# A change to a kernel

A Trainium2 kernel in raw Bass. Each change is traced through the code before it is run; then its result is given, and at the end why.

## The inputs

From the reference program:

~~~python
D_MODEL = 1024
BATCH = 1
SEQ = 512
DEPTH = 1
PLE_DIM = 256
MLA_HEADS = 4
QK_NOPE_DIM = 128
QK_ROPE_DIM = 64
QK_HEAD_DIM = QK_NOPE_DIM + QK_ROPE_DIM
V_HEAD_DIM = 128
Q_LORA_RANK = 256
KV_LORA_RANK = 128
ROPE_THETA = 10000.0
MLA_WIDTH = MLA_HEADS * V_HEAD_DIM
Q_BLOCK = 128
MLSTM_HEADS = 4
MLSTM_HEAD_DIM = 128
MLSTM_WIDTH = MLSTM_HEADS * MLSTM_HEAD_DIM
CONV_WIDTH = 4
CHUNK = 64
D_MIX = MLA_WIDTH + MLSTM_WIDTH
IN_SIZES = (Q_LORA_RANK, KV_LORA_RANK, QK_ROPE_DIM, MLSTM_WIDTH, MLSTM_WIDTH, MLSTM_WIDTH, MLSTM_WIDTH, MLSTM_HEADS, MLSTM_HEADS)
D_IN = sum(IN_SIZES)
D_FF = ((8 * D_MODEL + 3 * 256 - 1) // (3 * 256)) * 256
EPS = 1e-6
DIFF_HEADS = 4
DIFF_HEAD_DIM = 64
DIFF_WIDTH = DIFF_HEADS * 2 * DIFF_HEAD_DIM
FOX_HEADS = 8
FOX_HEAD_DIM = 64
FOX_WIDTH = FOX_HEADS * FOX_HEAD_DIM
MIX_WIDTH = DIFF_WIDTH + FOX_WIDTH
IN_COLS = 3 * DIFF_WIDTH + 3 * FOX_WIDTH + FOX_HEADS
D_FF_2 = 4 * D_MODEL
N_BUCKETS = 32
MAX_DISTANCE = 128
NEG = -1e30
def setup_inputs(seed=0):
    out = dict(first_inputs(seed))
    for name, value in second_inputs(seed + 1).items():
        if name != "x":
            out[name + "_2"] = value
    return out
def setup_inputs(seed=0):
    import zlib
    import numpy as np
    out = dict(_drawn_inputs(seed))
    spreads = {}
    factors = {'q_norm': 4.841,
     'kv_norm': 2.756,
     'conv_b': 14.835,
     'gate_bias_i': 200.0,
     'b_f_2': 48.032,
     'lam_q1_2': 200.0,
     'lam_k1_2': 4.229,
     'lam_q2_2': 120.336,
     'lam_k2_2': 21.592,
     'subln_g_2': 2.743,
     'mlstm_norm': 5.226}
    for name, (base, spread) in spreads.items():
        noise = np.random.default_rng([zlib.crc32(name.encode()), seed]).standard_normal(out[name].shape)
        drawn = base * np.exp(spread * noise) if base else spread * noise
        out[name] = __import__('jax').numpy.asarray(drawn.astype(out[name].dtype))
    for name, factor in factors.items():
        out[name] = (out[name] * factor).astype(out[name].dtype)
    return out
~~~

## The kernel

This version passes the check below. Parts that the changes do not touch are left out, as marked.

~~~python
import math
from contextlib import ExitStack
import numpy as np
import concourse.bass as bass
from concourse import mybir
F32 = mybir.dt.float32
F32R = mybir.dt.float32r
I32 = mybir.dt.int32
ALU = mybir.AluOpType
ACT = mybir.ActivationFunctionType
AXIS_X = mybir.AxisListType.X
P = 128
S = 512
ST = S // P
# ... lines 15 to 19 left out
ML_H, ML_D, ML_W, TAPS = 4, 128, 512, 4
# ... lines 21 to 45 left out
CONV = [f"m{c}{h}" for h in range(ML_H) for c in "qk"]
DENSE = [f"m{c}{h}" for h in range(ML_H) for c in "qko"[:2 + (h < 2)]] + ["mo2", "mo3"]
PHASES = [("mv", 4), ("rg", 1), ("cq0", 1), ("cq1", 1), ("ckv", 1)] + [(key, 1) for key in DENSE] + [
          ("exp0", 1), ("exp1", 1), ("exp2", 1), ("out1", KD), ("glu_rest", 2 * KF1 - 4), ("down1", 3 * KD), ("proj", 2), ("ple", KD),
          ("dq0", 1), ("dk0", 1), ("dv", 4), ("dq1", 1), ("dk1", 1), ("dq2", 1), ("dk2", 1), ("dq3", 1), ("dk3", 1),
          ("fq0", 1), ("fk0", 1), ("gates2", 1), ("fq1", 1), ("fk1", 1), ("fv", 4),
          ("fq2", 1), ("fk2", 1), ("fq3", 1), ("fk3", 1), ("out2a", KD // 2), ("out2b", KD // 2),
          ("up_0_rest", HALF2 - 4), ("down_0", 2 * KD), ("up_1", HALF2), ("down_1", 2 * KD)]
GROUP = 4
SLAB0, NSLABS = {}, 0
for _name, _n in PHASES:
    SLAB0[_name] = NSLABS
# ... lines 58 to 79 left out
NORM_NO, SQ0, ADD0, RSTD0 = {}, {}, {}, {}
_sq = _add = NRSTD = 0
for _n, (_name, _t, _a) in enumerate(NORMS):
    NORM_NO[_name], SQ0[_name], ADD0[_name] = _n, _sq, _add
# ... lines 84 to 101 left out
SPLITS = ([f"mv{t}" for t in range(ST)] + ["kpe0", "kpe1"] + CONV[0:2] + ["cq0", "cq1", "ckv"] + CONV[2:]
          + ["qpe0"] + [f"v{t}" for t in range(ST)] + ["kn0", "qn0", "kn1", "qn1", "qpe1", "kn2", "kn3", "qn2", "qn3"] + ["p0", "p1"]
          + ["dq0", "dk0"] + [f"bias{h}" for h in range(4)] + [f"dv{t}" for t in range(ST)]
          + ["dq1", "dk1", "dq2", "dk2", "dq3", "dk3", "fq0", "fk0", "fq1", "fk1"]
          + ["ncum"] + [f"fv{t}" for t in range(ST)] + ["fq2", "fk2", "fq3", "fk3"])
SPLIT_NO = {name: n for n, name in enumerate(SPLITS)}
ATTN = ["ml", "mla", "df", "fx"]
PASSES = {"first": ("ml", "mla"), "df": ("df",), "fx": ("fx",)}
HEADS = {"ml": ML_H, "mla": MLA_H, "df": DF_H, "fx": FX_H}
PER_UNIT = {"ml": (1, 1), "mla": (1, 1), "df": (2, 2), "fx": (1, 1)}
# ... lines 112 to 124 left out
EXPANSIONS = {0: "qpe0", 1: "qpe1", 3: "v0", 5: "v1", 7: "v2", 8: "v3", 10: "kn0", 11: "qn0", 13: "kn1", 14: "qn1",
              16: "qpe2", 17: "qpe3", 19: "kn2", 20: "kn3", 21: "qn2", 23: "qn3"}
EXPANDED = list(EXPANSIONS.values())
EXPANSION_SLAB = {key: ("exp0", "exp1", "exp2")[(key in ("kn0", "kn1", "kn2", "kn3", "qn0", "qn1")) + 2 * (key in ("qpe2", "qpe3", "qn2", "qn3"))]
                  for key in EXPANDED}
EXPANSION_BLOCK = {"qpe0": 0, "qpe1": 2, "v0": 4, "v1": 4, "v2": 4, "v3": 4, "kn0": 0, "kn1": 1, "kn2": 2, "kn3": 3, "qn0": 4, "qn1": 6,
                   "qpe2": 0, "qpe3": 2, "qn2": 4, "qn3": 6}
LAST_EXPANSION = ("v3", "kn3", "qn3")
ML_STAT, ML_SPREAD = 24, 26
GATE_TANH = {4: 2, 10: 3}
FILLS = {"first": ({step: (key, 0, KD) for step, key in EXPANSIONS.items()}
                   | {ML_STAT: ("mlstat", 0, KD)} | {ML_SPREAD + h: (f"mlnorm{h}", 0, KD) for h in range(ML_H)}
                   | {32: ("out1_0", 4, 6), 33: ("out1_0", 6, 8), 34: ("out1_1", 4, 6), 35: ("out1_1", 6, 8)}),
         "df": (halves("dk1", 0, 1) | halves("dq2", 2, 3) | halves("dk2", 4, 5) | halves("dq3", 6, 7) | halves("dk3", 8, 9)
# ... lines 139 to 145 stand in the diff
def fill_begun(a, step):
    f = FILLS[a].get(step)
    return f[0] if f and f[1] == 0 else None
def fill_ended(a, step):
    f = FILLS[a].get(step)
    return f[0] if f and f[2] == (KD // 2 if f[0][:2] == "oa" else KD) else None
PROJECTED = ["dq0", "dk0", "dq1", "dk1", "dq2", "dk2", "dq3", "dk3", "fq0", "fk0", "fq1", "fk1", "fq2", "fk2", "fq3", "fk3"]
SCORE0, EXP0, UNIT0, HEAD0 = {}, {}, {}, {}
_s = _e = _u = _h = 0
for _name in ATTN:
    SCORE0[_name], EXP0[_name], UNIT0[_name], HEAD0[_name] = _s, _e, _u, _h
# ... lines 157 to 166 left out
DF_SPREAD_BANKS = (0, 1, 5, 7)
CONVERT_AHEAD = {1: 7, 2: 8, 3: 9, 5: 10, 7: 11, 9: 12}
CONVERT_BEFORE = {1: 7, 2: 8, 4: 9, 6: 10, 8: 11, 10: 12}
PAIR_START, PAIR_COLS = (0, 3 * P), 11 * P
MIX_HI, MIX_LO, SET = 0, 8, 16
QH, QL, KH, KL, VH, VL, BIAS = (SET + n for n in (0, 4, 8, 12, 16, 20, 12))
A_QPE, A_KPE_H, A_KPE_L = (SET + 25, SET + 29, SET + 8, SET + 12), SET + 27, SET + 28
# ... lines 174 to 180 stand in the diff
HALF = P // 2
def df_tiles(h):
    first = SET + 6 * (h % 2)
    return {"q": (first, first + 1), "k": (first + 2, first + 3), "low": (first + 4, first + 5)}
FX_TILES = [{"q": (40, 41), "one": (42, 43), "k": (44, 45), "low": (12, 13)},
            {"q": (16, 17), "one": (18, 19), "k": (20, 21), "low": (14, 15)},
            {"q": (22, 23), "one": (24, 25), "k": (26, 27), "low": (28, 29)},
            {"q": (40, 41), "one": (42, 43), "k": (44, 45), "low": (30, 31)}]
def head_rows(j):
    return slice(j * HALF, (j + 1) * HALF)
def operand_tiles(key):
    h = int(key[2])
    return (df_tiles(h) if key[0] == "d" else FX_TILES[h])[key[1]]
def low_tiles(key):
# ... lines 195 to 201 stand in the diff
def at(n, it, per):
    return it * per + n
def at_head(a, step, lag):
    first = 0
    for other in PASSES[a] if a in PASSES else PASSES["first"]:
        if other == a:
            break
# ... lines 209 to 213 left out
def plan_psum(sem):
    uses, freed = {}, {}
    def use(key, bank, full, free, turns=1, step=0):
        uses[key] = (bank, freed.get(bank), full)
        freed[bank] = (free[0], free[1] + (turns - 1) * step)
    def slab(name, n=0):
        return (sem.slab_used, SLAB0[name] + n + 1)
    def split(name):
        return (sem.operand_lo, SPLIT_NO[name] + 1)
# ... lines 223 to 226 left out
    def fill(key):
        own = SECOND_FILL_BANK if key in SECOND_FILLS else STAT_BANK
# ... lines 229 to 234 left out
        elif key in EXPANDED:
            n = EXPANDED.index(key)
            filled = slab(EXPANSION_SLAB[key]) if key in LAST_EXPANSION else (sem.expanded, sum(k not in LAST_EXPANSION for k in EXPANDED[:n + 1]))
            use(key, own, filled, (sem.rope_read, 2 + int(key[3])) if key[:3] == "qpe" else split(key))
# ... lines 239 to 242 left out
            filled = (sem.spread_ready, NORM_NO["ml"] + 1) if h == ML_H - 1 else (sem.ml_spread, h + 1)
# ... lines 244 to 246 left out
    def attention(g):
        for step in range(units_of(g) + LAG_TAIL[g]):
            if fill_begun(g, step) and fill_begun(g, step) not in SECOND_FILLS:
                fill(fill_begun(g, step))
        for v in range(units_of(g)):
            a, u = unit_at(g, v)
            per, _ = PER_UNIT[a]
            for j in range(per):
                n = SCORE0[a] + per * u + j
                free = (sem.gated, u + 1) if a == "ml" else (sem.exp_done, EXP0[a] + PER_UNIT[a][1] * u + j + 1)
# ... lines 257 to 259 left out
            if u % ST == ST - 1:
                n = HEAD0[a] + u // ST
                free = {"ml": (sem.ml_kept, u // ST + 1), "df": (sem.ctx_read, u // ST + 1),
                        "fx": (sem.ctx_summed, u // ST + 1) if u // ST < FX_H - 1 else (sem.mix_lo, FX_SPLIT[FX_H - 1] + 1)}
                use(("ctx", a, u // ST), CTX_BANKS[a][u // ST % len(CTX_BANKS[a])], (sem.ctx_ready, (UNIT0[a] + u + 1) // 2), free.get(a, (sem.mix_lo, n + 1)))
    def second_fills(g):
        for step in range(units_of(g) + LAG_TAIL[g]):
            if fill_begun(g, step) in SECOND_FILLS:
                fill(fill_begun(g, step))
    for t in range(ST):
        use(f"mv{t}", t, slab("mv", 3), split(f"mv{t}"))
# ... lines 271 to 275 left out
    for n, name in enumerate(DENSE):
# ... lines 277 to 279 left out
        taken = (sem.gate_in, int(name[2]) + 1) if name[1] == "o" else (sem.conv_in, CONV.index(name) + 1)
# ... lines 281 to 296 left out
        use(("first", "glu", i), i, (sem.group_done, 1), glu_free(i))
# ... lines 298 to 312 left out
    for t in range(ST):
        use(f"dv{t}", t, slab("dv", 3), split(f"dv{t}"))
# ... lines 315 to 317 left out
    for t in range(ST):
        use(f"fv{t}", (2, 6, 3, 4)[t], slab("fv", 3), split(f"fv{t}"))
# ... lines 320 to 337 left out
                use(("first", "up", i), (0, 1, 4, 5)[i], (sem.group_done, 2), (sem.relu_done, i + 1))
# ... lines 339 to 351 left out
    return uses
class Semaphores:
    def __init__(self, new):
        self.slab_hi = new("slab_hi")
        self.slab_lo = new("slab_lo")
# ... lines 357 to 367 left out
        self.sq_done = new("sq_done")
# ... lines 369 to 393 left out
        self.operand_lo = new("operand_lo")
        self.out_gate = new("out_gate")
# ... lines 396 to 398 left out
        self.exp_done = new("exp_done")
# ... lines 400 to 404 left out
        self.ctx_ready = new("ctx_ready")
# ... lines 406 to 410 left out
        self.ml_kept = new("ml_kept")
# ... lines 412 to 468 left out
def build(nc, xT, pT_in, pos_in, cols_in, square_in, onehot_in, relb_in, stream, out):
    scratch = nc.dram_tensor("bias_rows", [DF_H, S], F32, kind="Internal").ap()
    decay_rows = nc.dram_tensor("decay_rows", [ML_H, S], F32, kind="Internal").ap()
    with ExitStack() as ctx:
        def sb(name, shape, dt):
            return ctx.enter_context(nc.sbuf_tensor(name, shape, dt))
# ... lines 475 to 480 left out
        early = nc.alloc_sbuf_tensor_at("early", [P, SET, S], F32, offset=arena_at + -arena_at % 32)
# ... lines 482 to 502 left out
        bank = [ctx.enter_context(nc.psum_tensor(f"bank{n}", [P, S], F32)) for n in range(8)]
# ... lines 504 to 511 left out
        sem = Semaphores(lambda name: ctx.enter_context(nc.semaphore(name)))
        uses = plan_psum(sem)
        aside_loaded = [ctx.enter_context(nc.semaphore(f"aside_loaded{n}")) for n in range(GROUP)]
        slab_loaded = [ctx.enter_context(nc.semaphore(f"slab_loaded{n}")) for n in range(2)]
        key_twice = [ctx.enter_context(nc.semaphore(f"key_twice{h}")) for h in range(DF_H)]
        fox_query_set = [ctx.enter_context(nc.semaphore(f"fox_query_set{p}")) for p in range(FX_H // 2)]
        fox_key_set = [ctx.enter_context(nc.semaphore(f"fox_key_set{p}")) for p in range(FX_H // 2)]
        fox_rows_set = [ctx.enter_context(nc.semaphore(f"fox_rows_set{h}")) for h in range(FX_H)]
        decay_loaded = [ctx.enter_context(nc.semaphore(f"decay_loaded{h}")) for h in range(ML_H)]
        x_loaded = [ctx.enter_context(nc.semaphore(f"x_loaded{k}")) for k in range(KD)]
        def full(eng, key, it=0, step=0):
            b, _, (filled, value) = uses[key]
            eng.wait_ge(filled, at(value, it, step))
            return bank[b]
# ... lines 526 to 558 left out
        def decays(h):
            n = DECAYS[h]
            return early[:, n] if n < SET else arena[:, n].bitcast(F32)
# ... lines 562 to 581 left out
        block = ctx.enter_context(nc.Block())
        @block.sync
        def _(sp):
# ... lines 585 to 600 left out
            def twice(h):
                sp.wait_ge(sem.operand_lo, SPLIT_NO[f"dk{h}"] + 1)
# ... lines 603 to 606 left out
            def fox_query(p):
                sp.wait_ge(sem.operand_hi, SPLIT_NO[f"fq{p}"] + 1)
# ... lines 609 to 611 left out
            def fox_key(p):
                sp.wait_ge(sem.operand_hi, SPLIT_NO[f"fk{p}"] + 1)
# ... lines 614 to 616 left out
            def fox_rows():
                sp.wait_ge(sem.operand_lo, SPLIT_NO["ncum"] + 1)
# ... lines 619 to 663 left out
        def _(pool):
# ... lines 665 to 667 left out
            def sum_of_squares(name):
                for k in range(1, KD):
                    pool.wait_ge(sem.sq_done, SQ0[name] + k + 1)
# ... lines 671 to 675 left out
            pool.wait_ge(sem.r_done, 1)
            pool.dma_start(decay_rows, tiles[0:ML_H, PROB]).then_inc(sem.decay_stored, 16)
            pool.wait_ge(sem.decay_stored, 16)
            pool.wait_ge(sem.operand_lo, SPLIT_NO["ckv"] + 1)
            pool.wait_ge(sem.stat_ready, NORM_NO["ckv"] + 1)
            for h in range(ML_H):
                pool.dma_start(decays(h), decay_rows[h].partition_broadcast(P)).then_inc(decay_loaded[h], 16)
# ... lines 683 to 690 stand in the diff
            pool.dma_start(scratch, bias_rows).then_inc(sem.bias_stored, 16)
            pool.wait_ge(sem.bias_stored, 16)
            for h in GATE_TANH.values():
                pool.wait_ge(sem.out_tanh, h - 1)
                nc.gpsimd.tensor_scalar(t(MO + h), t(MO + h), 1.0, 0.5, ALU.add, ALU.mult).then_inc(sem.out_gate, 1)
            pool.wait_ge(sem.hidden_scaled, KF1)
            for k in range(2):
# ... lines 698 to 703 left out
            def picked(p):
                pool.wait_ge(sem.operand_hi, SPLIT_NO[f"fq{p}"] + 1)
# ... lines 706 to 717 left out
        def _(pe):
            def claim(key):
                b, before, _ = uses[key]
                if before:
                    pe.wait_ge(*before)
                return bank[b]
# ... lines 724 to 746 left out
            def first_of_all(key):
# ... lines 748 to 754 left out
                for i in range(ST):
                    pe.matmul(bank[uses[f"{key}{i}"][0]][:, :], x_hi[i], lo, start=False, stop=False)
                pe.wait_ge(sem.u_lo, 1)
                for i in range(ST):
                    pe.matmul(bank[uses[f"{key}{i}"][0]][:, :], x_lo[i], hi, start=False, stop=False)
            def tokens(key, name, fresh=None, norm=None):
                for n in range(KD // 2):
# ... lines 762 to 764 left out
                    for k in (2 * n, 2 * n + 1):
# ... lines 766 to 769 left out
                        for i in range(ST):
                            o = claim(f"{key}{i}") if k == 0 else bank[uses[f"{key}{i}"][0]]
# ... lines 772 to 777 left out
            def group(keys, name, r):
                for n in range(KD // 2):
                    slot = arrived(name, n)
                    for k in (2 * n, 2 * n + 1):
                        u_ready(r, k)
                        for i, key in enumerate(keys):
                            o = claim(key) if k == 0 else bank[uses[key][0]]
                            last = three(o[:, :], slab(0, slot, (k % 2) * GROUP + i), gate_u(k), k == 0, k == KD - 1)
                    last.then_inc(sem.slab_used, 1)
            def group_by_parts(keys, name, r, between):
                for c, part_ in enumerate(PARTS):
                    for k in range(KD):
# ... lines 790 to 793 left out
                        for i, key in enumerate(keys):
                            o = claim(key) if c == 0 and k == 0 else bank[uses[key][0]]
# ... lines 796 to 803 left out
            def stat(name):
                o = claim(("stat", name))
                if name == "cq":
                    pe.wait_ge(sem.sq_done, SQ0[name] + 2)
# ... lines 808 to 815 left out
                if "post" in name or not ADDS[name]:
                    pe.wait_ge(sem.sq_done, SQ0[name] + SQUARES[name])
# ... lines 818 to 830 left out
            def projection(key, first=0, end=KD):
                if first == 0:
                    claim(key)
                slot, o = arrived(key), bank[uses[key][0]]
# ... lines 835 to 838 left out
            def fx_fill(key, first, end):
# ... lines 840 to 847 left out
                o, slot = bank[uses[key][0]], arrived("out2a", m // 2)
# ... lines 849 to 867 left out
            def attention(g, score, values, fill=projection):
                units, unit0 = units_of(g), UNIT0[PASSES[g][0]]
                for step in range(units + LAG_TAIL[g]):
# ... lines 871 to 883 left out
                    if step < units:
                        a, n = unit_at(g, step)
                        score[a](n, n // ST, n % ST)
                    v = step - LAG_PV[g]
                    if 0 <= v < units and v % 2:
                        a, n = unit_at(g, v)
                        h, i = n // ST, n % ST
# ... lines 891 to 896 stand in the diff
                        if a == "fx" and h < FX_H - 1:
                            both_parts(both, alone, h, i).then_inc(sem.ctx_ready, 1)
                            if step in FILLS[g]:
                                fill(*FILLS[g][step])
                            continue
                        for j in (0, i, *range(1, i)):
                            c = PAIR_START[i // 2] + j * 2 * P
# ... lines 904 to 923 left out
            for n in range(WARM):
                pe.matmul(bank[STAT_BANK][:, :], warm.to_broadcast([P, P]), warm.to_broadcast([P, S]), start=True, stop=True)
# ... lines 926 to 953 left out
            def ml_score(n, h, i):
                w = (i + 1) * P
                o = claim(("score", "ml", n, 0))
                if i == 0:
                    pe.wait_ge(sem.operand_lo, SPLIT_NO[CONV[2 * h + 1]] + 1)
                three(o[:, 0:w], pair(QH + h, QL + h, cols_=slice(i * P, w)), pair(KH + h, KL + h, cols_=slice(0, w)),
                      True, True).then_inc(sem.score_ready, 1)
            def head_stats(name, squares, done):
                o = claim(("stat", name))
                for h in range(4):
                    pe.wait_ge(sem.sq_done, SQ0[name] + h + 1)
# ... lines 965 to 975 left out
            def expansion(key):
                name, first = EXPANSION_SLAB[key], EXPANSION_BLOCK[key]
                slot = arrived(name)
                if key[0] == "q":
                    pe.wait_ge(sem.operand_lo, SPLIT_NO["cq1"] + 1)
                    last = features(key, slot, first, [rank(0), rank(1)])
                else:
                    pe.wait_ge(sem.operand_lo, SPLIT_NO["ckv"] + 1)
# ... lines 984 to 989 left out
            def first_fill(key, first, end):
# ... lines 991 to 993 left out
                    head_stats("ml", lambda h: early[:, ML_SQ[h]], sem.ml_stat)
                elif key[:6] == "mlnorm":
                    if key == "mlnorm0":
                        pe.wait_ge(sem.rstd_done, NORM_NO["ml"] + 1)
                    head_spread("ml", int(key[6]), sem.ml_spread)
                elif key[:4] == "out1":
# ... lines 1000 to 1005 left out
                    o = bank[uses[("out1", m, 0)][0]]
# ... lines 1007 to 1010 left out
            def mla_score(n, h, i):
                w = (i + 1) * P
                o = claim(("score", "mla", n, 0))
                if n == 0:
                    pe.wait_ge(sem.square_cast, 1)
                if i == 0:
                    pe.wait_ge(sem.operand_lo, SPLIT_NO[f"qn{h}"] + 1)
# ... lines 1018 to 1025 left out
            attention("first", {"ml": ml_score, "mla": mla_score}, {"ml": ml_values, "mla": mla_values}, first_fill)
            def out1(m, c, part_, between=None):
                s, begun = OUT1[m], m < 2
                o = bank[uses[("out1", m, c)][0]] if begun else claim(("out1", m, c))
# ... lines 1030 to 1057 left out
            def glu(it):
                for i in range(4):
                    slot = arrived("glu", i, it, 4)
                    o = claim(("next", "glu", 4 * it + i)) if isinstance(it, int) else bank[uses[("glu", i)][0]]
# ... lines 1062 to 1074 left out
            def down1(it):
                for i in range(2):
                    o = None
                    for n in range(3):
                        slot = arrived("down1", 3 * i + n, it, 6)
                        if n == 0:
                            key = ("down1", i)
                            o = claim(key) if first_turn(it) else bank[uses[key][0]]
# ... lines 1083 to 1092 left out
            pe.wait_ge(sem.operand_lo, SPLIT_NO["p1"] + 1)
# ... lines 1094 to 1119 left out
            def df_score(n, h, i):
                w = (i + 1) * P
                if n == 0:
                    pe.wait_ge(sem.operand_lo, SPLIT_NO["bias3"] + 1)
                if i == 0:
                    pe.wait_ge(sem.operand_lo, SPLIT_NO[f"dk{h}"] + 1)
# ... lines 1126 to 1142 left out
            for n in range(KD // 2):
                slot = arrived("fv", n)
                for k in (2 * n, 2 * n + 1):
                    for i in range(ST):
                        o = claim(f"fv{i}") if k == 0 else bank[uses[f"fv{i}"][0]]
# ... lines 1148 to 1154 left out
            def fx_score(n, h, i):
# ... lines 1156 to 1158 left out
                if i == 0:
                    pe.wait_ge(sem.operand_lo, SPLIT_NO[f"fk{p}"] + 1)
# ... lines 1161 to 1196 left out
            for half in range(2):
                first_loop = 0 if half else GROUP // 2
                peeled = 1 if half else 3 * GROUP // 2
                def up(it, half=half, first_loop=first_loop):
                    for i in range(2):
# ... lines 1202 to 1204 left out
                        o = claim(key) if isinstance(it, int) else bank[uses[key][0]]
# ... lines 1206 to 1218 left out
                def down(it, tiles_=range(2), half=half):
                    for i in tiles_:
                        o = None
                        for n in range(2):
                            slot = arrived(f"down_{half}", 2 * i + n, it, 4)
                            if n == 0:
                                key = ("down", half, i)
                                free = sem.half_copied if half == 0 else sem.half_added
                                o = claim(key) if first_turn(it) else bank[uses[key][0]]
# ... lines 1228 to 1255 left out
            pe.wait_ge(sem.sq_done, SQ0["mlp_post_2_b"] + 1)
# ... lines 1257 to 1261 left out
        def _(act):
# ... lines 1263 to 1288 left out
            def square_into(name, k, src):
# ... lines 1290 to 1298 left out
                nc.scalar.activation(dst, src, ACT.Square).then_inc(sem.sq_done, 1)
# ... lines 1300 to 1313 left out
            def pre_hi_by_parts(r, name, norm, gain, between, begun=0):
                for c, part_ in enumerate(PARTS):
                    for k in range(KD):
# ... lines 1317 to 1319 left out
                        if c:
                            nc.scalar.activation(t(k), h_sb[:, k], ACT.Square).then_inc(sem.sq_done, 1)
# ... lines 1322 to 1328 left out
            def attention(g, softmax, head, filled=None, convert=None, contexts=None):
                units, unit0 = units_of(g), UNIT0[PASSES[g][0]]
                for step in range(units + LAG_TAIL[g]):
                    if contexts:
                        contexts(step)
                    key = fill_ended(g, step - 1)
# ... lines 1335 to 1339 left out
                    if 0 <= v < units:
                        a, n = unit_at(g, v)
                        if a == "mla" and n < 4:
# ... lines 1343 to 1370 left out
            def softmax_exp(a):
                def run(n, h, i, j):
                    e = EXP0[a] + PER_UNIT[a][1] * n + j
                    w = (i + 1) * P
                    act.wait_ge(sem.negmax_done, e - ML_H * ST + 1)
                    o = bank[uses[("score", a, n, j)][0]]
                    nc.scalar.activation(tiles[:, PROB + exp_slot(a, n, j), 0:w], o[:, 0:w], ACT.Exp, bias=negmax[:, e:e + 1],
                                         accum_out=rowsum[:, e:e + 1]).then_inc(sem.exp_done, 1)
# ... lines 1379 to 1399 left out
            def rank_square(n):
                act.wait_ge(sem.rank_copied, n + 1)
                nc.scalar.activation(early[:, RANK_SQ[n]], early[:, RANK_RAW[n]], ACT.Square).then_inc(sem.sq_done, 1)
# ... lines 1403 to 1410 left out
            def convolved(n):
# ... lines 1412 to 1416 left out
                operand_hi(CONV[n], ar((KH if keys else QH) + h), acc, ML_SCALE if keys else 1.0)
# ... lines 1418 to 1421 left out
            for i, name in enumerate(DENSE):
# ... lines 1423 to 1431 left out
                n = CONV.index(name)
# ... lines 1433 to 1439 left out
                if n >= 2:
                    act.wait_ge(sem.operand_lo, SPLIT_NO[CONV[n - 2]] + 1)
# ... lines 1442 to 1464 left out
            def ml_exp(n, h, i, j):
# ... lines 1466 to 1472 left out
                    nc.scalar.activation(tiles[:, e, 0:w - P], decays(h)[:, 0:w - P], ACT.Exp, bias=bias)
                nc.scalar.activation(tiles[:, e, w - P:w], early[:, DECAYS_MASKED[h], w - P:w], ACT.Exp, bias=bias).then_inc(sem.exp_done, 1)
            def mla_head(step):
                h = at_head("mla", step, LAG_HEAD["mla"])
                if h is not None:
                    nc.scalar.activation(ar(MIX_HI + h), full(act, ("ctx", "mla", h))[:, :], ACT.Copy).then_inc(sem.mix_hi, 1)
            def first_contexts(step):
# ... lines 1480 to 1486 stand in the diff
                if step in ROTARY_SPLIT:
                    n = ROTARY_SPLIT[step]
                    act.wait_ge(sem.rope_added, 2 + n)
                    stacked_hi(f"qpe{n}", A_QPE[2 * n:2 * n + 2], t(TMP), MLA_SCALE)
                if step in GATE_TANH:
                    h = GATE_TANH[step]
                    act.wait_ge(sem.gate_in, h + 1)
# ... lines 1494 to 1500 left out
            def first_convert(step):
                if step in FIRST_CONVERT:
                    slab_hi(SLAB0[FIRST_CONVERT[step]])
                elif step == SECOND_OUT:
                    out_hi(OUT1, 1)
            attention("first", {"ml": ml_exp, "mla": softmax_exp("mla")}, first_head, first_filled, first_convert, first_contexts)
            def copy_and_square(name, norm, slabs, it):
                for i in range(2):
# ... lines 1509 to 1514 left out
                    nc.scalar.activation(t(SQ + i), o[:, :], ACT.Square).then_inc(sem.sq_done, 1)
                    nc.scalar.activation(tiles[:, m], o[:, :], ACT.Copy).then_inc(sem.out_copied, 1)
            nc.scalar.activation(root_table[:, :], col("one"), ACT.Sqrt)
            def out1(m, c, part_):
# ... lines 1519 to 1521 left out
                nc.scalar.activation(tiles[:, SQ + m % 2, part_], o[:, part_], ACT.Square).then_inc(sem.sq_done, 1)
# ... lines 1523 to 1596 left out
            def next_hi(k):
                act.wait_ge(sem.h_done, H0["ple"] + k + 1)
                nc.scalar.activation(u_hi[:, k], h_sb[:, k], ACT.Copy, scale=col("ln_attn_pre_2", k)).then_inc(sem.u_hi, 1)
                nc.scalar.activation(t(k), h_sb[:, k], ACT.Square).then_inc(sem.sq_done, 1)
# ... lines 1601 to 1629 left out
            def projected_hi(key):
                n = PROJECTED.index(key)
                scale = {"dq": DF_SCALE, "fq": FX_SCALE}.get(key[:2], 1.0)
# ... lines 1633 to 1656 left out
            for h in range(DF_H):
# ... lines 1658 to 1660 left out
                nc.scalar.activation(t(SQ + h % 2), kept[:, h], ACT.Square).then_inc(sem.sq_done, 1)
# ... lines 1662 to 1683 left out
            def fx_head(step):
                h = at_head("fx", step, LAG_HEAD["fx"])
                if h == FX_H - 1:
                    own = fx_split_rows(h)
                    nc.scalar.activation(arena[own, MIX_HI + 4 + h // 2], full(act, ("ctx", "fx", h))[head_rows(0), :], ACT.Copy).then_inc(sem.mix_hi, 1)
                elif h is not None:
                    o = full(act, ("ctx", "fx", h))
# ... lines 1691 to 1700 left out
            def ob(m, c, part_):
# ... lines 1702 to 1704 left out
                nc.scalar.activation(tiles[:, SQ + m % 2, part_], tiles[:, m, part_], ACT.Square).then_inc(sem.sq_done, 1)
            def late_ob(m):
                act.wait_ge(sem.out_summed, m + 1 + KD // 2)
                act.wait_ge(sem.ssum_done, ADD0["post_2_b"] + max(m - 5, 0))
                nc.scalar.activation(tiles[:, SQ + m % 2, LATE], tiles[:, m, LATE], ACT.Square).then_inc(sem.sq_done, 1)
# ... lines 1710 to 1736 left out
            for half in range(2):
# ... lines 1738 to 1751 left out
                def down(it, tiles_=range(2), half=half):
                    for i in tiles_:
# ... lines 1754 to 1759 left out
                        else:
# ... lines 1761 to 1765 left out
                            nc.scalar.activation(t(SQ + i), tiles[:, m], ACT.Square).then_inc(sem.sq_done, 1)
# ... lines 1767 to 1771 left out
            for c, (name, part_) in enumerate((("mlp_post_2", EARLY), ("mlp_post_2_b", LATE))):
                act.wait_ge(sem.half_added, KD + c)
                act.wait_ge(sem.ssum_done, ADD0["mlp_post_2"] + KD - 1)
                nc.scalar.activation(tiles[:, SQ + 1, part_], tiles[:, KD - 1, part_], ACT.Square).then_inc(sem.sq_done, 1)
# ... lines 1776 to 1780 left out
        def _(dve):
# ... lines 1782 to 1794 left out
            def slab_lo(s, it=0, step=0):
                s += 1
                if isinstance(it, int) and at(s, it, step) >= NSLABS:
                    return
                dve.wait_ge(sem.slab_hi, at(s + 1, it, step))
                low(w_lo[:, s % 2], raw[:, s % 2], w_hi[:, s % 2]).then_inc(sem.slab_lo, 1)
# ... lines 1801 to 1805 left out
            def operand_lo(name, dst, src, hi, scale=1.0):
                dve.wait_ge(sem.operand_hi, SPLIT_NO[name] + 1)
                low(dst, src, hi, scale).then_inc(sem.operand_lo, 1)
            def stacked_lo(name, hi, lo, src, scale, swap):
                dve.wait_ge(sem.operand_hi, SPLIT_NO[name] + 1)
# ... lines 1811 to 1813 left out
                ins.then_inc(sem.operand_lo, 1)
            def split_bank(name, hi, lo, scale=1.0):
                operand_lo(name, ar(lo), bank[uses[name][0]][:, :], ar(hi), scale)
# ... lines 1817 to 1819 left out
            def add_square(name, k, it=0, step=0, before=0):
                dve.wait_ge(sem.sq_done, at(SQ0[name] + k + 1, it, step))
# ... lines 1822 to 1824 left out
            def add_part(name, n, m, part_):
                dve.wait_ge(sem.sq_done, SQ0[name] + n + 1)
                dve.wait_ge(sem.ssum_done, ADD0[name] + n + (not name.endswith("_b")))
                tt(tiles[:, SSUM, part_], tiles[:, SSUM, part_], tiles[:, SQ + m % 2, part_], ALU.add).then_inc(sem.ssum_done, 1)
            def add_all(name, first=1, end=KD):
                for k in range(first, end):
                    dve.wait_ge(sem.sq_done, SQ0[name] + k + 1)
# ... lines 1832 to 1912 left out
                    scaled(2)
                    for k in range(2, KD):
                        if k + 1 < KD:
                            scaled(k + 1)
                        added(k)
                        lower(k - 1)
                    lower(KD - 1)
            def attention(g, normalise, maxima, head, taken, split=None, convert=None, contexts=None):
                units, unit0 = units_of(g), UNIT0[PASSES[g][0]]
                for step in range(units + LAG_TAIL[g]):
                    if contexts:
                        contexts(step)
                    key = fill_ended(g, step - 1)
                    if g != "first":
                        head(step)
                        if key:
                            taken(key)
                    v = step - LAG_NORM
                    if 0 <= v < units:
                        a, n = unit_at(g, v)
                        normalise[a](n)
                    v = step - LAG_LO[g]
                    if 0 <= v < units:
                        a, n = unit_at(g, v)
                        w = (v % ST + 1) * P
                        dve.wait_ge(sem.pT_hi, unit0 + v + 1)
                        low(transposed(1, v % ST), by_key_tile(bank[uses[("pT", a, n)][0]], w),
                            transposed(0, v % ST)).then_inc(sem.pT_lo, 1)
                    if key and g == "first" and taken:
                        taken(key)
                    if step < units:
# ... lines 1944 to 1951 stand in the diff
                    elif key and key[:2] == "oa":
                        if int(key[2]) % 2 == 0:
                            slab_lo(SLAB0["out2a"] + int(key[2]) // 2)
                    elif key:
                        slab_lo(SLAB0[key])
                    if g == "first":
                        head(step)
            def row_maxima(a):
                per = PER_UNIT[a][1]
                def run(step):
                    w = (step % ST + 1) * P
                    for j in range(per):
                        e = EXP0[a] + per * step + j
# ... lines 1965 to 1968 left out
            def softmax(a, normalise):
                per = PER_UNIT[a][1]
                def run(v):
                    e = EXP0[a] + per * v
                    dve.wait_ge(sem.exp_done, e + per)
# ... lines 1974 to 2047 left out
            for n in range(2):
                operand_lo(f"kpe{n}", arena[n * ROPE:(n + 1) * ROPE, A_KPE_L], tiles[low_rows, TMP], arena[low_rows, A_KPE_H])
# ... lines 2050 to 2056 left out
            dve.wait_ge(sem.operand_lo, SPLIT_NO["kpe1"] + 1)
            link(nc.vector.tensor_tensor_scan(m, r, r, 0.0, ALU.max, ALU.max))
            tt(bm, m, a, ALU.add).then_inc(sem.gate_scanned, 1)
            def convolved(n):
                h, keys = n // 2, n % 2
                dve.wait_ge(sem.conv_silu, n + 1)
                operand_lo(CONV[n], ar((KL if keys else QL) + h), conv_tile(n), ar((KH if keys else QH) + h), ML_SCALE if keys else 1.0)
# ... lines 2064 to 2075 left out
            for i, name in enumerate(DENSE):
# ... lines 2077 to 2083 left out
                n = CONV.index(name)
                h = n % 2 * ML_H + n // 2
                acc, o = conv_tile(n), conv_input(n)
                z = full(dve, CONV[n])
# ... lines 2088 to 2106 left out
                elif n == 2:
                    for k, name in enumerate(("cq0", "cq1", "ckv")):
                        operand_lo(name, ar(RANK_LOW[k]), early[:, RANK_RAW[k]], ar(RANK[k]))
            dve.wait_ge(sem.gate_cols_done, 1)
            def qpe_taken(key):
                n, swapped = divmod(int(key[3]), 2)
                if not swapped:
                    dve.wait_ge(sem.operand_lo, SPLIT_NO["qpe0" if n else "kpe1"] + 1)
# ... lines 2115 to 2127 left out
            def first_split(key):
                if key[0] == "v":
                    operand_lo(key, u_lo[:, int(key[1])], bank[uses[key][0]][:, :], u_hi[:, int(key[1])])
                elif key[:2] == "kn":
                    operand_lo(key, u_lo[:, 4 + int(key[2])], bank[uses[key][0]][:, :], u_hi[:, 4 + int(key[2])])
                elif key[:2] == "qn":
                    split_bank(key, QH + int(key[2]), QL + int(key[2]), MLA_SCALE)
            def ml_gate(v):
                h, i = v // ST, v % ST
                w = (i + 1) * P
                e = EXP0["ml"] + v
                o = full(dve, ("score", "ml", v, 0))
                dve.wait_ge(sem.exp_done, e + 1)
                if v >= 2:
                    dve.wait_ge(sem.pT_ready, UNIT0["ml"] + v - 1)
                p = tiles[:, PROB + prob_slot("ml", v), 0:w]
                stt(p, o[:, 0:w], 1.0, tiles[:, PROB + exp_slot("ml", v, 0), 0:w], ALU.mult, ALU.mult,
                    accum_out=rowsum[:, e:e + 1]).then_inc(sem.gated, 1)
# ... lines 2146 to 2154 left out
            def mla_head(step):
                h = at_head("mla", step, LAG_HEAD["mla"])
                if h is not None:
                    mix_low(HEAD0["mla"] + h, slice(0, P), h, bank[uses[("ctx", "mla", h)][0]][:, :])
            guard = neg_m[:, 0:ML_H * ST]
            def ml_guard():
                dve.wait_ge(sem.least_done, 1)
                dve.wait_ge(sem.gated, ML_H * ST)
                dve.wait_ge(sem.exp_done, EXP0["ml"] + ML_H * ST)
                by_head = guard.rearrange("p (h i) -> p h i", i=ST)
                sums = rowsum[:, EXP0["ml"]:EXP0["ml"] + ML_H * ST].rearrange("p (h i) -> p h i", i=ST)
                least = exp_m[:, :].rearrange("p (i h) -> p h i", h=ML_H)
                link(stt(by_head, sums, -1.0, least, ALU.mult, ALU.max))
                link(stt(by_head, by_head, SMALLEST, sums, ALU.max, ALU.max))
                link(stt(guard, guard, EPS, guard, ALU.mult, ALU.mult))
# ... lines 2170 to 2185 stand in the diff
                if 0 <= h < ML_H:
                    dve.wait_ge(sem.ml_hi, h + 1)
                    low(ar(MIX_LO + 4 + h), t(TMP + h % 2), ar(MIX_HI + 4 + h)).then_inc(sem.ml_lo, 1)
# ... lines 2189 to 2197 stand in the diff
            def sum_squares(name, norm, slabs, it):
                for i in range(2):
                    for n in range(slabs):
                        slab_lo(SLAB0[name] + slabs * i + n, it, 2 * slabs)
                    add_square(norm, i, it, 2, before=1 + i)
            dve.wait_ge(sem.bias_stored, 16)
            clear_sum("attn_post")
# ... lines 2205 to 2255 left out
            for k in range(2):
                operand_lo(f"p{k}", u_lo[:, 6 + k], t(TMP + k), u_hi[:, 6 + k])
# ... lines 2258 to 2307 left out
            def projected(key):
                n = PROJECTED.index(key)
                o = full(dve, key)
                if n:
                    dve.wait_ge(sem.operand_lo, SPLIT_NO[PROJECTED[n - 1]] + 1)
                tt(t(TMP), o[:, :], t(RSTD), ALU.mult).then_inc(sem.projected, 1)
            def projected_lo(key):
                scale = {"dq": DF_SCALE, "fq": FX_SCALE}.get(key[:2], 1.0)
# ... lines 2316 to 2323 left out
            for b in range(DF_H):
                operand_lo(f"bias{b}", bias_tile(1, b), tiles[:, MO + b, 0:BIAS_W], bias_tile(0, b))
# ... lines 2326 to 2336 left out
            def df_head(step):
                h = at_head("df", step, LAG_HEAD["df"])
                if h is not None:
                    o = full(dve, ("ctx", "df", h))
# ... lines 2341 to 2368 left out
            dve.wait_ge(sem.operand_hi, SPLIT_NO["ncum"] + 1)
            low(forget_rows[GATE_F_ROW:GATE_F_ROW + FX_H, :], f, forget_rows[rows, :])
            low(forget_rows[HALF + GATE_F_ROW:HALF + GATE_F_ROW + FX_H, :], f, forget_rows[rows, :]).then_inc(sem.operand_lo, 1)
# ... lines 2372 to 2383 left out
            for i in range(ST):
                hi, lo = fx_value_parts(i)
                operand_lo(f"fv{i}", lo, fx_bank(bank[uses[f"fv{i}"][0]]), hi, rstds[:, RSTD0["pre_2"], i:i + 1])
# ... lines 2387 to 2392 left out
            def fx_head(step):
                h = at_head("fx", step, LAG_HEAD["fx"])
                if h is not None:
                    o, own, p = full(dve, ("ctx", "fx", h)), head_rows(h % 2), h // 2
# ... lines 2397 to 2543 left out
    o, first = each_tile(i["w_out"], 0, D), by_group(np.concatenate(gate_up[:GROUP], axis=1))
# ... lines 2545 to 2562 left out
    first = by_group(i["w_up_2"])
# ... lines 2564 to 2566 left out
        first = GROUP * P if half == 0 else FF2 // 2
# ... lines 2568 to 2628 left out
~~~

## The check

Each version is built for the chip and then run in the instruction-level simulator with its race detector on. The run must end, and the outputs must be finite and agree with the reference within bounds. A version can fail by a data race, a semaphore race, a deadlock, NaN or inf, wrong values, a read of memory that it has not written, or a refusal by the build. The simulator fills memory that was never written with NaN and refuses most reads of bytes that still belong to an earlier tile.

## Change 1, to the kernel above

~~~diff
--- before.py
+++ after.py
@@ -139,7 +139,7 @@
                 | halves("fq0", 10, 11) | halves("fk0", 12, 13) | halves("gates2", 14, 15) | halves("fq1", 16, 17) | halves("fk1", 18, 19)),
          "fx": (quarters("fq2", 0) | quarters("fk2", 4) | quarters("fq3", 8) | quarters("fk3", 12)
                 | eighth(0, 16) | eighth(1, 18) | eighth(2, 20) | eighth(3, 23) | eighth(4, 25) | eighth(5, 28) | eighth(6, 31) | eighth(7, 34))}
-FIRST_CONVERT = {3: "exp0", 9: "exp1", 22: "exp2"}
+FIRST_CONVERT = {5: "exp0", 10: "exp1", 22: "exp2"}
 ROTARY_SPLIT = {3: 0, 19: 1}
 SECOND_OUT = 24
 ASIDE_HI, ASIDE_LO = 34, 35
@@ -174,7 +174,7 @@
 RANK, RANK_LOW = (0, 1, 2), (8, 9, 10)
 RANK_RAW, RANK_SQ = (4, 5, 6), (12, 13, 14)
 ML_KEPT, ML_SQ = (4, 5, 6, 7), (12, 13, 14, 11)
-DECAYS, DECAYS_MASKED = (6, 14, SET + 24, SET + 26), (4, 13, 5, 3)
+DECAYS, DECAYS_MASKED = (6, 14, SET + 24, SET + 26), (4, 13, 3, 11)
 POS, TURNS = 15, 7
 SIN, COS = POS, TURNS
 ARENA = SET + 30
@@ -195,7 +195,7 @@
     h = int(key[2])
     return (df_tiles(h) if key[0] == "d" else FX_TILES[h])["low"]
 PROB, MO, TMP, SSUM, SQ, RSTD, NTILES = 0, 4, 8, 10, 11, 13, 14
-SECOND_FILL_BANK, SECOND_FILLS = 6, ("qpe3", "kn3", "qn3", "mlnorm0", "mlnorm2", "fk2", "fk3", "oa1", "oa3", "oa5", "oa7")
+SECOND_FILL_BANK, SECOND_FILLS = 6, ("qpe1", "v1", "v3", "qn0", "qn1", "qpe3", "kn3", "qn3", "mlnorm0", "mlnorm2", "fk2", "fk3", "oa1", "oa3", "oa5", "oa7")
 PT_BANKS, STAT_BANK = {"ml": (3, 4), "mla": (3, 4), "df": (3, 4), "fx": (2, 3, 4)}, 7
 SCORE_BANKS = {"ml": (2, 0, 1), "mla": (0, 1, 2), "df": (0, 1, 2, 6), "fx": (0, 1)}
 CTX_BANKS = {"ml": (5,), "mla": (5,), "df": (5,), "fx": (5,)}
@@ -683,8 +683,8 @@
             pool.wait_ge(sem.square_loaded, 16)
             for h in range(ML_H):
                 pool.wait_ge(decay_loaded[h], 16)
-                if h == ML_H - 1:
-                    pool.wait_ge(sem.operand_lo, SPLIT_NO[CONV[6]] + 1)
+                if h >= 2:
+                    pool.wait_ge(sem.operand_lo, SPLIT_NO[CONV[4 + h]] + 1)
                 nc.gpsimd.tensor_tensor(early[:, DECAYS_MASKED[h]].rearrange("p (i k) -> p i k", k=P), decays(h).rearrange("p (i k) -> p i k", k=P),
                                         square[:, 1:2].to_broadcast([P, ST, P]), ALU.add).then_inc(sem.decay_masked, 1)
             pool.wait_ge(sem.bias_near, 1)
@@ -891,6 +891,9 @@
                         b, before, _ = uses[("ctx", a, h)]
                         if i == 1 and before:
                             pe.wait_ge(*before)
+                        squared = {"ml": h, "mla": ML_H * (h == 0)}.get(a, 0)
+                        if i == 1 and squared:
+                            pe.wait_ge(sem.sq_done, SQ0["ml"] + squared)
                         pe.wait_ge(sem.pT_lo, unit0 + v + 1)
                         rows = head_rows(0) if a == "fx" and h == FX_H - 1 else slice(0, P)
                         both, alone = bank[b][rows, (i - 1) * P:(i + 1) * P], bank[b][rows, i * P:(i + 1) * P]
@@ -1480,7 +1483,7 @@
                 h = at_head("ml", step, LAG_HEAD["ml"])
                 if h is not None:
                     if h:
-                        act.wait_ge(sem.exp_done, EXP0["ml"] + 2 * ST)
+                        act.wait_ge(sem.exp_done, EXP0["ml"] + (4 if h == ML_H - 1 else 2) * ST)
                     nc.scalar.activation(early[:, ML_SQ[h]], full(act, ("ctx", "ml", h))[:, :], ACT.Square).then_inc(sem.sq_done, 1)
                 mla_head(step)
             def first_head(step):
@@ -1944,8 +1947,9 @@
                         a, n = unit_at(g, step)
                         if a in maxima:
                             maxima[a](n)
-                    if key and split:
-                        split(key)
+                    split_key = fill_ended(g, step - 2) if g == "first" else key
+                    if split_key and split:
+                        split(split_key)
                     key = fill_begun(g, step - (g != "first"))
                     if convert:
                         convert(step)
@@ -2170,16 +2174,15 @@
             def first_contexts(step):
                 h = at_head("ml", step, LAG_HEAD["ml"])
                 if h is not None:
-                    dve.wait_ge(sem.sq_done, SQ0["ml"] + h + 1)
+                    o = full(dve, ("ctx", "ml", h))
                     dve.wait_ge(sem.out_gate, h + 1)
-                    o = bank[uses["ctx", "ml", h][0]]
                     stt(early[:, ML_KEPT[h]], o[:, :], col("mlstm_norm", h), t(MO + h), ALU.mult, ALU.mult).then_inc(sem.ml_kept, 1)
                 mla_head(step)
             def first_head(step):
                 if step == ML_STAT - 3:
                     ml_guard()
-                if step in ROTARY_SPLIT:
-                    n = ROTARY_SPLIT[step]
+                if step - 1 in ROTARY_SPLIT:
+                    n = ROTARY_SPLIT[step - 1]
                     both = A_QPE[2 * n:2 * n + 2]
                     stacked_lo(f"qpe{n}", both, both, t(TMP), MLA_SCALE, swap=True)
                 h = step - ML_SPREAD - 2
@@ -2189,9 +2192,9 @@
                 if step == ASIDE_LO:
                     aside_lo(FIRST["glu"][0])
             def first_convert(step):
-                if step in FIRST_CONVERT:
-                    slab_lo(SLAB0[FIRST_CONVERT[step]])
-                elif step == SECOND_OUT:
+                if step - 1 in FIRST_CONVERT:
+                    slab_lo(SLAB0[FIRST_CONVERT[step - 1]])
+                elif step - 1 == SECOND_OUT:
                     out_lo(OUT1, 1)
             attention("first", {"ml": ml_gate, "mla": softmax("mla", one_softmax("mla"))}, {"mla": row_maxima("mla")}, first_head, first_taken,
                       first_split, first_convert, first_contexts)
~~~

### Trace

1. The hunks in order.
- `FIRST_CONVERT`: exp0 moves from step 3 to 5, exp1 from 9 to 10.
- `DECAYS_MASKED`: heads 2 and 3 move from `early` tiles 5, 3 to 3, 11.
- `SECOND_FILLS` gains qpe1, v1, v3, qn0, qn1, which move from bank 7 to bank 6.
- Pool: heads 2 and 3 wait on `operand_lo` for CONV[6] and CONV[7].
- PE: a new `sq_done` wait before the first context matmul of a head.
- ACT `first_contexts`: head 3 waits `exp_done` at `EXP0["ml"] + 16` instead of + 8.
- DVE `attention`: splits of pass "first" come one step later.
- DVE `first_contexts`: waits `ctx_ready` through `full` instead of `sq_done`; reads the ctx bank.
- DVE `first_head`: `stacked_lo` one step later.
- DVE `first_convert`: `slab_lo` and `out_lo` one step later.

2. The ctx bank. `CTX_BANKS["ml"]` is `(5,)`, so every ml head has bank 5. ACT reads it whole:
`nc.scalar.activation(early[:, ML_SQ[h]], full(act, ("ctx", "ml", h))[:, :], ACT.Square).then_inc(sem.sq_done, 1)`.
DVE reads it whole in `stt(early[:, ML_KEPT[h]], o[:, :], ...)`. Both cover 128 partitions and 512 fp32 columns, all four quadrants. Before the change `dve.wait_ge(sem.sq_done, SQ0["ml"] + h + 1)` placed the DVE read after the ACT read.

3. After the change, what orders the two reads? With `UNIT0["ml"]` = 0, head h fills at `ctx_ready` = (4h + 4) // 2: 2, 4, 6, 8. Both engines wait on that same value, and both use `at_head("ml", step, LAG_HEAD["ml"])`, so they act on the same step number.
- The other DVE wait is `out_gate >= h + 1`. For h = 2, 3 Pool raises it after `out_tanh`, which ACT raises at steps 4 and 10 (`GATE_TANH`). Head 2's context needs unit 11 and head 3's unit 15, so those tanh instructions come before the square. The wait says nothing about the square.
- `contexts(step)` is the first call of the step on DVE, so any `exp_done` wait DVE passed belongs to an earlier step, before the square in ACT's stream.
- On the ACT side the only extra wait is `exp_done`, its own counter. Nothing waits on `ml_kept`.
So for head 0 both reads are released by `ctx_ready >= 2` and are unordered; the same holds for heads 1, 2 and 3. The Trainium skill, page "PSUM — Partial Sum Buffer", states that a ScalarE read and a VectorE read of one bank and quadrant collide, reads against reads included, and that colliding readers mostly get wrong data. This is a bank conflict that no printed line closes.

4. The new PE wait: does it close step 3? It closes only the write after read. Bank 5 is freed by `(sem.ml_kept, h + 1)`, which no longer implies the square is done. For ml h = 1, 2, 3 at i == 1 PE waits `sq_done >= SQ0["ml"] + h`, the square of head h − 1. For mla head 0 it waits `SQ0["ml"] + 4`, all four squares. Head 0 of ml has `squared` = 0 and needs none. PE's overwrite is covered, while the two readers stay unordered with each other.

5. Writes into `ML_KEPT = (4, 5, 6, 7)`. The dropped `sq_done` wait also ordered these after ACT's earlier reads of the same tiles.
- Tile 4 is `DECAYS_MASKED[0]`, read by `ml_exp` for units 0 to 3. `ml_gate` waits `exp_done >= e + 1` for those units before their probabilities exist, and the context of head 0 follows them. Closed.
- Tile 5 was the masked tile of head 2 and is no longer used for it.
- Tile 6 is `DECAYS[0]`, read in units 1 to 3, written at h = 2, after DVE has passed `exp_done` for unit 11. Pool's read of it precedes `decay_masked`; the ACT wait on that counter is left out.
- Tile 7 is COS (`TURNS`), written at h = 3. Its DVE readers in `qpe_taken` are left out; their steps are not changed by this diff.

6. New masked tiles. Tile 11 is `ML_SQ[3]`. ACT squares into it at h = 3 after `exp_done >= EXP0["ml"] + 16`, which covers units 12 to 15, the readers of `DECAYS_MASKED[3]` = 11. That closes the same-engine write after read. Pool writes tile 3 after CONV[6] is split and tile 11 after CONV[7]. `conv_tile` and `conv_input` are left out, so the earlier owners of 3 and 11 are not shown; the old code guarded tile 3 with the same CONV[6] wait. The operands remain SBUF, legal for GpSimd.

7. Bank 6. The expansion fills run qpe1 (step 1), v1 (5), v3 (8), qn0 (11), qn1 (14), qpe3 (17), kn3 (20), qn3 (23). Bank 7 keeps the expansion fills qpe0 (0), v0 (3), v2 (7), kn0 (10), kn1 (13), qpe2 (16), kn2 (19), qn2 (21). `second_fills` chains bank 6 in step order through `freed`, and from v1 to qn3 `claim` waits on the predecessor's `split` or `rope_read`. The score, pT and ctx banks of this pass are 0 to 5. The call site of `second_fills` is left out.

8. Later splits: can PE and DVE block each other? A fill at step s is split on DVE at step s + 2. The next fill on the same bank comes at least two steps later: kn2 at 19 is split at 21, and qn2 at PE step 21 waits for it. In DVE step 21 the calls before the split are `contexts`, `normalise`, the pT `low`, `taken` and `maxima` for unit 21. If PE issues the fill before the score of its step, `maxima` would wait on a score that sits behind the fill. The lines that place this fill are left out, so this is not decided. The passing code has a like pattern at kn0 (10), split 11, qn0 (11) on bank 7, with `maxima` holding only "mla"; in the ml steps no score is awaited there. For mla steps the passing code has kn2 (19), split 20, and qn2 (21), with one step of slack that is now gone. A possible deadlock stays open on unseen lines. The v2 case, split at 9 and kn0 at 10, has room.

9. Order of `operand_lo` increments against `SPLITS`. The new DVE order: qpe0 at step 4, v0 at 5, v1 7, v2 9, v3 10, kn0 12, qn0 13, kn1 15, qn1 16, qpe1 at the end of step 20, kn2 21, kn3 22, qn2 23, qn3 25. This equals the list, so counts keep their meaning. `t(TMP)` read by `stacked_lo` for qpe0 at step 4 is next written at qpe2's `qpe_taken`, behind the wait on `SPLIT_NO["qpe0"] + 1`.

10. Slab conversion. DVE now converts at steps 6, 11, 23, ACT at 5, 10, 22. `slab_lo(s)` adds one to s, so step 6 prepares exp1, first needed at step 10, and step 11 prepares exp2, needed at 16. Slab exp0 is last used by v3 at step 8; if exp2 takes its slot of two, conversion at 10 follows that use. Each `slab_lo` still waits on `slab_hi`.

11. Weighing. The unordered ACT and DVE reads of bank 5 stand on printed lines and occur at head 0, before any mla step. The deadlock of step 8 is only possible, rests on unseen lines and would come near step 21. The forecast is a PSUM bank conflict between the `Square` and the `stt`, provided the detector counts two readers as the skill does.

Verdict before the run: it fails with a data race (chance of passing: 42 in 100).

### Result

The version failed with a data race.

~~~text
PsumBankConflict: PSUM bank conflict (core 0): DVE READ(bank5) and the earlier Activation READ(bank5) both use PSUM bank 5, partitions 0-31, and nothing orders them: the earlier instruction is Activation instruction #118 and engine DVE is only synchronized with Activation instructions through #113.
Prior Instruction I-6446 : ACT Activation wait:S[ctx_ready]>=2 out=[dt.float32@early_50_set+6144:[[8192, 128], [1, 512]]] in=[dt.float32@bank5_set:[[512, 128], [1, 512]], 0, 1, 0] func=ActivationFunctionType.Square  update:S[sq_done]++1
Current Instruction I-8402 : DVE TensorScalarPtr wait:S[out_gate]>=1 out=[dt.float32@early_50_set+2048:[[8192, 128], [1, 512]]] in=[dt.float32@bank5_set:[[512, 128], [1, 512]], dt.float32@cols_set+67:[[134, 128], [1, 1]], dt.float32@tiles_set+2048:[[7168, 128], [1, 512]]] op0=AluOpType.mult reverse0=False op1=AluOpType.mult reverse1=False apply_transpose=False is_tensor_scalar_addr=False is_scalar_tensor_tensor=True is_tensor_tensor_scan=False negate_second_output=False  update:S[ml_kept]++1
~~~

## Trying a fix

Step 3 already found it: ACT I-6446 is the `Square` released by `ctx_ready` at 2, and DVE I-8402 is the head 0 `stt` with `out_gate` at 1; both read `bank5`. The lost `sq_done` wait set it off. Restoring that wait after `full` orders all four heads' reads.

~~~diff
--- before.py
+++ after.py
@@ -2176,4 +2176,5 @@
                 if h is not None:
                     o = full(dve, ("ctx", "ml", h))
+                    dve.wait_ge(sem.sq_done, SQ0["ml"] + h + 1)
                     dve.wait_ge(sem.out_gate, h + 1)
                     stt(early[:, ML_KEPT[h]], o[:, :], col("mlstm_norm", h), t(MO + h), ALU.mult, ALU.mult).then_inc(sem.ml_kept, 1)
~~~

The count `SQ0["ml"] + h + 1` is raised by the same head's `Square`, so the bank 5 reads become ordered. That square waits only on contexts and earlier exponentials, so no cycle is seen. The new PE wait becomes redundant but harmless. What remains is the risk hidden by the first stop: later splits near step 21, and the unseen owners of `early` tiles 3 and 11. Both look likely to hold. Chance of passing: 80 in 100.

The patched version passed the check.

The run confirms that the restored `sq_done` wait orders the two reads and that the rest of the change passes with it; the patched version was not run on a chip. The patch cures the fault. It gives up the part that let the `stt` run ahead of the `Square`. The PE wait and the `ctx_ready` wait in `full` are now redundant. The forecast guessed at the unseen owners of `early` tiles 3 and 11.

## Why change 1 failed

The rule comes from the Trainium skill, page "PSUM — Partial Sum Buffer": two engines may not access one bank and quadrant at once, reads against reads included. Before the change the `sq_done` wait held the `stt` until the square had completed. That page reports error 1004 and mostly wrong data for colliding readers, so a run on the chip can go wrong when the two reads overlap.

The trace in hindsight. The forecast was right. Step 3 decided it, naming head 0 and both readers; the message settles step 11's proviso that two reads count. Step 3's "Nothing waits on `ml_kept`" is too wide: PE waits on it before it reuses bank 5, as step 4 says, though that does not order the two reads of one head. The patched version keeps the two-step split and ends, so the deadlock that step 8 left open does not arise in the simulator. Steps 5 (tiles 6 and 7), 6, 7 and 8 rested on left-out lines; step 10 left exp2's slot as an "if", which the printed `w_lo[:, s % 2]` settles: exp0 and exp2 share a slot.

To carry over. When a wait on another engine's completion is replaced by a wait on the producer of a PSUM bank, check whether the old wait also kept ScalarE and VectorE reads of that bank apart. Two reads of one bank and quadrant by different engines need an order between them.
